# A change to a kernel

A Trainium2 kernel in raw Bass. Each change is traced through the code before it is run; then its result is given, and at the end why.

## The inputs

From the reference program:

~~~python
D_MODEL = 1024
BATCH = 1
SEQ = 1024
DEPTH = 1
DEC_BATCH = 8
DEC_SEQ = 1
PAST_LEN = 2048
PAGE_SIZE = 128
NSA_HEADS = 8
NSA_KV_HEADS = 2
NSA_HPG = NSA_HEADS // NSA_KV_HEADS
HEAD_DIM = 64
CMP_LEN = 32
CMP_STRIDE = 16
CMP_RATIO = CMP_LEN // CMP_STRIDE
CMP_HIDDEN = 256
SEL_BLOCK = 64
SEL_TOPK = 16
WINDOW = 512
Q_BLOCK = 128
SEL_BIG = 1e9
HG_HEADS = 4
HG_DK = 128
HG_DV = 128
HG_CHUNK = 64
REL_BUCKETS = 32
REL_MAX_DIST = 4096
D_FF = ((8 * D_MODEL // 3 + 127) // 128) * 128
CONV_W = 3
DN_ALPHA = (2.0 * DEPTH) ** 0.25
DN_BETA = (8.0 * DEPTH) ** -0.25
LN_EPS = 1e-5
NSA_QW = NSA_HEADS * HEAD_DIM
NSA_KVW = NSA_KV_HEADS * HEAD_DIM
HG_KW = HG_HEADS * HG_DK
HG_VW = HG_HEADS * HG_DV
IN_SIZES = (NSA_QW,) + (NSA_KVW,) * 6 + (3 * NSA_HEADS, HG_KW, HG_KW, HG_VW, HG_VW, 2 * D_MODEL)
D_IN = sum(IN_SIZES)
kernel_name = "nsa_hgrn2_parallel_deepnorm_adaln_step"
~~~

The reference program's inputs, by name, type and shape:

~~~text
x_prompt: float32 [1, 1024, 1024]
x_sample: float32 [8, 1, 1024]
cache_cmp_k: float32 [1, 160, 128, 2, 64]
cache_cmp_v: float32 [1, 160, 128, 2, 64]
cache_sel_k: float32 [1, 160, 128, 2, 64]
cache_sel_v: float32 [1, 160, 128, 2, 64]
cache_win_k: float32 [1, 8, 512, 2, 64]
cache_win_v: float32 [1, 8, 512, 2, 64]
state_hgrn: float32 [1, 8, 4, 128, 128]
state_ffn_conv: float32 [1, 8, 2, 2816]
page_table: int32 [8, 16]
c_prompt: float32 [1, 1024]
c_sample: float32 [8, 1024]
rel_table: float32 [32, 8]
hg_lower_bounds: float32 [2, 512]
w_ada: float32 [1, 1024, 6144]
b_ada: float32 [1, 6144]
w_in: float32 [1, 1024, 5400]
cmp_w1: float32 [1, 2, 2048, 256]
cmp_b1: float32 [1, 2, 256]
cmp_w2: float32 [1, 2, 256, 64]
cmp_b2: float32 [1, 2, 64]
cmp_pe: float32 [1, 2, 32, 64]
w_nsa_o: float32 [1, 512, 1024]
hg_norm_w: float32 [1, 128]
w_hg_o: float32 [1, 512, 1024]
w_out: float32 [1, 1024, 1024]
ln1_g: float32 [1, 1024]
ln1_b: float32 [1, 1024]
w_up: float32 [1, 1024, 2816]
w_gate: float32 [1, 1024, 2816]
conv_w: float32 [1, 3, 2816]
conv_b: float32 [1, 2816]
w_down: float32 [1, 2816, 1024]
ln2_g: float32 [1, 1024]
ln2_b: float32 [1, 1024]
~~~

## The kernel

This version passes the check below. Parts that the changes do not touch are left out, as marked.

~~~python
from contextlib import ExitStack
import math
import numpy as np
import concourse.bass as bass
from concourse import mybir
ALU = mybir.AluOpType
ACT = mybir.ActivationFunctionType
AX = mybir.AxisListType
F32 = mybir.dt.float32
F32R = mybir.dt.float32r
I32 = mybir.dt.int32
U32 = mybir.dt.uint32
P = 128
D = 1024
KD = D // P
L = 1024
NT = L // P
NB = 8
T = L + NB
PAST = 2048
HEADS, KV, HD = 8, 2, 64
HPG = HEADS // KV
GD = KV * HD
STRIDE, CLEN = 16, 32
HID = 256
# ... lines 26 to 28 left out
CH = 128
NCD = CH - 1
NCP = L // STRIDE - 1
# ... lines 32 to 49 left out
    half = BUCKETS // 2
# ... lines 51 to 86 left out
def build(nc, a, o):
# ... lines 88 to 90 left out
    def sem(name):
        if name in stores:
            return stores[name]
        held.append(nc.alloc_semaphore(name))
        return held[-1]
# ... lines 96 to 99 left out
    def sb(where, name, shape, dt=F32, side=None):
        return where.enter_context(nc.sbuf_tensor(name, shape, dt, side=side))
    with ExitStack() as ctx:
        PS = ctx.enter_context(nc.psum_tensor("PS", [P, 8, 512], F32))
        m = {}
        m["ident"] = sb(ctx, "ident", [P, P])
        m["adaT"] = sb(ctx, "adaT", [P, 6 * KD, NB + 1])
        m["epsc"] = sb(ctx, "epsc", [P, 1])
        m["cT"] = sb(ctx, "cT", [P, KD, 32])
# ... lines 109 to 129 left out
                    m["Qz"] = sb(dec, "Qz", [P, NB * 72], side="right")
                    m["Qd"] = sb(dec, "Qd", [P, NB * HEADS], side="right")
                    m["rows"] = sb(dec, "cache_rows", [P, NB], I32, side="right")
# ... lines 133 to 166 left out
    def __init__(self, eng, sem, n=0):
        self.eng, self.sem, self.n = eng, sem, n
# ... lines 169 to 174 left out
    def then(self, ins):
        self(ins)
        self.wait()
LATE = (4, 5, 6, 7, 8, 9, 10, 11)
def modulation_and_norm(nc, a, o, m, PS, sem):
    ident, adaT, hTh, hTl, epsc, cT, bT, gsum = (m[x] for x in ("ident", "adaT", "hTh", "hTl", "epsc", "cT", "bT", "gsum"))
    w_dram = a["w_ada"][0].rearrange("(k p) n -> p k n", p=P)
    consts_in, c_in, x_in = sem("m_consts_in"), sem("m_c_in"), [sem("m_x_in0"), sem("m_x_in1")]
    WR = 3
    w_in = [sem(f"m_w_in{i}") for i in range(WR)]
# ... lines 185 to 189 left out
    with ExitStack() as st:
        def sb(name, shape, dt=F32):
            return st.enter_context(nc.sbuf_tensor(name, shape, dt))
# ... lines 193 to 195 left out
        arow = sb("ada_rows", [P, 2, 512])
# ... lines 197 to 202 left out
        rows = [P] * NT + [NB]
# ... lines 204 to 350 left out
class SplitWeights:
    def __init__(self, nc, st, sem, name, width):
        self.raw = st.enter_context(nc.sbuf_tensor(name + "_raw", [P, 2, 4, width], F32))
# ... lines 354 to 381 left out
def products(pe, PS, events, weights, mm_done, even_read, odd_read, h_in=()):
    unit = -1
    for e, (u, left, right, rows, cols) in enumerate(events):
# ... lines 385 to 397 left out
def project_attention(nc, a, o, m, PS, sem):
    kv, qT, ksT, kwT, bg, ident = (m[x] for x in ("kv", "qT", "ksT", "kwT", "bg", "ident"))
    w_dram = a["w_in"][0].rearrange("(k p) n -> p k n", p=P)
    mm_done, spilled = sem("pa_mm_done"), sem("pa_spilled")
    even_read, odd_read, kT_done, kT_read, stored = (sem("pa_" + x) for x in ("even_read", "odd_read", "kT_done", "kT_read", "stored"))
    with ExitStack() as st:
        UW = 2 * GD + 3 * HEADS
        weights = SplitWeights(nc, st, sem, "w_att", UW)
        units = [(Z_KC, 2 * GD), (Z_KS, 2 * GD), (Z_KW, UW), (Z_Q, 2 * GD), (Z_Q + P, 2 * GD)]
# ... lines 407 to 418 left out
        KVQ = 3 * (NT + 1)
        block = st.enter_context(nc.Block())
        @block.sync
        def _(sp):
            for u, (z0, cols) in enumerate(units):
                for s in range(2):
                    weights.room(sp, 2 * u + s)
                    if z0 < Z_KC:
                        wq = weights.raw[:, s, :, 0:cols].rearrange("p k (j g c) -> p k j g c", j=2, g=KV)
                        for g in range(KV):
                            for k in range(4):
                                src = w_dram[:, 4 * s + k, z0 + 256 * g:z0 + 256 * g + P].rearrange("p (j c) -> p j c", j=2)
# ... lines 431 to 471 left out
        def read(eng, e, done):
            eng.wait_ge(mm_done, e + 1)
            r, cols = events[e][3:]
            src = PS[0:r, e % 8, 0:cols]
            if eng is nc.scalar:
                ins = eng.activation(dst[e], src, ACT.Copy, scale=1.0 if e < KVQ else QSCALE)
            elif e < KVQ:
                ins = eng.tensor_copy(dst[e], src)
            else:
                ins = eng.tensor_scalar(dst[e], src, QSCALE, None, ALU.mult)
# ... lines 482 to 510 left out
def compress(nc, a, o, m, PS, sem):
    ident, kcT, vc, kcTp, vcp, Qz, Qd, qT, rowsI = (m[x] for x in ("ident", "kcT", "vc", "kcTp", "vcp", "Qz", "Qd", "qT", "rows"))
    adaT, cT, bT, gsum = (m[x] for x in ("adaT", "cT", "bT", "gsum"))
    wa_in, wa_done, wa_read, wa_back, wa_added = (sem("cp_wa_" + x) for x in ("in", "done", "read", "back", "added"))
    caches = [a[x][0].rearrange("n (c s) g d -> (n c) (s g d)", s=STRIDE) for x in ("cache_cmp_k", "cache_cmp_v", "cache_sel_k")]
    loads, units = [], []
    for which in range(2):
        for pr in range(NB // 2):
            units.append((which, pr, (len(loads), len(loads) + 1)))
            loads += [(which, 2 * pr), (which, 2 * pr + 1)]
# ... lines 521 to 541 stand in the diff
        b1R = sb("b1_rows", [4, P])
# ... lines 543 to 563 stand in the diff
            sp.dma_start(part[:, :], a["c_pagepart"][:, :]).then_inc(pt_in, 16)
            sp.dma_start(cpart[:, :], a["c_chunkpart"][:, :]).then_inc(pt_in, 16)
# ... lines 566 to 568 left out
            for g in range(KV):
                sp.dma_start(b2k[HD * g:HD * g + HD, :], a["cmp_b2"][0, 0].rearrange("(d x) -> d x", x=1)).then_inc(small_in, 16)
                sp.dma_start(b2v[:, g, :], a["cmp_b2"][0, 1:2, :].to_broadcast([P, HD])).then_inc(small_in, 16)
# ... lines 572 to 607 stand in the diff
            pe.wait_ge(idx_ready, 1)
            pe.matmul(PS[:, 7, 0:NB], part[:, :], ptF[:, :], start=True, stop=True).then_inc(idx_mm, 1)
            pe.wait_ge(small_in, 16 * 9)
            pe.transpose(PS[:, 6, 0:32], peR[:, :], ident[0:32, 0:32])
            pe.transpose(PS[:, 6, 32:36], b1R[:, :], ident[0:4, 0:4]).then_inc(small_mm, 1)
            def late_rows(n):
                pe.wait_ge(wa_in, 16 * (n + 1))
                pe.wait_ge(hb_ready, n // (len(LATE) // 2) + 1)
                if n:
                    pe.wait_ge(wa_added, n)
# ... lines 618 to 624 stand in the diff
                for j in range(4):
                    last = pe.matmul(PS[:, 7, 9 * j:9 * j + 9], arow[:, P * j:P * j + P], gsum[:, :], start=True, stop=True)
                last.then_inc(wa_back, 1)
# ... lines 628 to 670 stand in the diff
                            last = pe.matmul(PS[HD * g:HD * g + HD, 6, 0:nb * nc_], w2[:, 0, hh, :], h[:, hh, :, g, :],
                                             start=hh == 0, stop=hh == 1)
                    else:
                        for b in range(nb):
                            for hh in range(2):
                                last = pe.matmul(PS[0:nc_, 6, GD * b + HD * g:GD * b + HD * g + HD], h[:, hh, b, g, :],
                                                 w2[:, 1, hh, :], start=hh == 0, stop=hh == 1)
                last.then_inc(l2_done, 1)
            for n in units[0][2]:
                chunk_transposes(pe, n)
            for u in range(NU):
                if u + 1 < NU:
                    for n in units[u + 1][2]:
                        chunk_transposes(pe, n)
# ... lines 685 to 752 stand in the diff
                if u + 1 < NU and n == units[u + 1][2][-1]:
# ... lines 754 to 760 stand in the diff
            v.wait_ge(pt_in, 48)
            v.tensor_copy(ptF[:, :], ptI[:, :]).then_inc(idx_ready, 1)
            own(v.memset(kcTp[:, :], 0.0))
            own(v.memset(vcp[:, :], 0.0))
            own.then(v.memset(Qz[:, :], 0.0))
# ... lines 766 to 776 left out
            v.wait_ge(idx_mm, 1)
            v.tensor_scalar(rowsI[:, :], PS[:, 7, 0:NB], 8.0, cpart[:, 0:1], ALU.mult, ALU.add).then_inc(idx_ready, 1)
# ... lines 779 to 786 stand in the diff
                v.wait_ge(l2_done, u + 1)
                if which == 0:
                    d = kcTp[:, 0:NCP] if pr is None else kcT[:, 2 * pr:2 * pr + 2, :]
                    s = PS[:, 6, 0:nb * nc_]
                    s = s if pr is None else s.rearrange("p (b n) -> p b n", b=nb)
                    v.tensor_scalar(d, s, b2k[:, 0:1], None, ALU.add).then_inc(l2_read, 1)
                else:
                    d = vcp[0:NCP, :].unsqueeze(1) if pr is None else vc[0:NCD, 2 * pr:2 * pr + 2, :]
# ... lines 795 to 805 stand in the diff
                    t0 = 4 * LATE[n]
                    v.wait_ge(wa_back, n + 1)
                    v.tensor_tensor(adaT[:, t0:t0 + 4, :], PS[:, 7, 0:36].rearrange("p (t n) -> p t n", n=9),
                                    bT[:, t0:t0 + 4, None].to_broadcast([P, 4, 9]), ALU.add).then_inc(wa_added, 1)
# ... lines 810 to 825 stand in the diff
    R = NB * HEADS
    NF = PAST // SELB - 2
    B_WIN, B_CMP, B_NEW = PAST, PAST + WIN, PAST + WIN + NCD
# ... lines 829 to 835 left out
    with ExitStack() as st:
        def sb(name, shape, dt=F32):
            return st.enter_context(nc.sbuf_tensor(name, shape, dt))
# ... lines 839 to 863 left out
        I = sb("imp_group", [R, PAST // SELB])
        G = sb("rank_gt", [R, NF, NF])
# ... lines 866 to 973 left out
        def _(v):
# ... lines 975 to 1011 left out
            mine = I[:, 1:NF + 1].unsqueeze(2).to_broadcast([R, NF, NF])
# ... lines 1013 to 1054 left out
def prompt_attention(nc, a, o, m, PS, sem):
    ident, kv, ksT, kwT, bg, kcTp, vcp, qT, oT = (m[x] for x in ("ident", "kv", "ksT", "kwT", "bg", "kcTp", "vcp", "qT", "oT"))
# ... lines 1057 to 1065 left out
    def tiles(i):
        return [("s", k) for k in range(i + 1)] + [("w", k) for k in window(i)] + [("c", 0)]
    groups, first = [], []
    for n, (j, i) in enumerate(steps):
        for g in range(KV):
            first.append(len(groups))
            mine = tiles(i)
# ... lines 1073 to 1078 left out
     o_scaled, o_added, pool_own, c_clear) = (sem("pt_" + x) for x in (
         "tab_in", "oh_in", "tab_ready", "rev_mm", "rev_read", "rev_out", "dve", "qk_done", "scored", "exp_done", "coef_done", "spread_done", "tr_done",
         "even_read", "odd_read", "pv_done", "o_scaled", "o_added", "pool_own", "c_clear"))
    toep_in, h_in = [sem("pt_toep_in0"), sem("pt_toep_in1")], sem("pt_h_in")
    with ExitStack() as st:
        def sb(name, shape, dt=F32):
            return st.enter_context(nc.sbuf_tensor(name, shape, dt))
# ... lines 1086 to 1096 left out
        cT = sb("coef_T", [P, 3, P])
# ... lines 1098 to 1333 left out
    iv, ohT, qh, kk, lf, fd, ident = (m[x] for x in ("iv", "ohT", "qh", "kk", "lf", "fd", "ident"))
    w_dram = a["w_in"][0].rearrange("(k p) n -> p k n", p=P)
    h_in = [sem(f"ph_h_in{n}") for n in range(3)]
    mm_done, even_read, odd_read, lb_in, lb_mm, lb_ready, lb_exp, dve, sig_done, f_ready = (sem("ph_" + x) for x in (
        "mm_done", "even_read", "odd_read", "lb_in", "lb_mm", "lb_ready", "lb_exp", "dve", "sig_done", "f_ready"))
# ... lines 1339 to 1343 left out
        units = [z + 256 * i for z in (Z_FH, Z_QH, Z_GH, Z_IH) for i in range(2)]
# ... lines 1345 to 1429 left out
    ident, iv, ss, qh, kk, lf = (m[x] for x in ("ident", "iv", "ss", "qh", "kk", "lf"))
# ... lines 1431 to 1436 left out
        def sb(name, shape, dt=F32):
            return st.enter_context(nc.sbuf_tensor(name, shape, dt))
# ... lines 1439 to 1441 left out
        X = sb("X", [P, 3, L])
# ... lines 1443 to 1628 left out
def hgrn_decode(nc, a, o, m, PS, sem):
    ident, iv, ss, qh, kk, fd = (m[x] for x in ("ident", "iv", "ss", "qh", "kk", "fd"))
    (s_in, i_ready, kr_mm, kr_ready, outer_done, dve, new_state, stored, ov_done, ov_read, oT_done, act_own, h_in) = (sem("hd_" + x) for x in (
        "s_in", "i_ready", "kr_mm", "kr_ready", "outer_done", "dve", "new_state", "stored", "ov_done", "ov_read", "oT_done", "act_own", "h_in"))
    with ExitStack() as st:
        def sb(name, shape, dt=F32):
            return st.enter_context(nc.sbuf_tensor(name, shape, dt))
# ... lines 1636 to 1698 left out
def hgrn_norm(nc, a, o, m, PS, sem):
    ident, iv, ss, ohT, epsc = (m[x] for x in ("ident", "iv", "ss", "ohT", "epsc"))
    w_in, sd_done, dve, scaled, normed, tr_done, read, h_in = (sem("hn_" + x) for x in ("w_in", "sd_done", "dve", "scaled", "normed", "tr_done", "read", "h_in"))
    with ExitStack() as st:
        nw = st.enter_context(nc.sbuf_tensor("norm_w", [P, DV], F32))
        block = st.enter_context(nc.Block())
        rows = [P] * NT + [NB]
# ... lines 1706 to 1752 left out
def merge_gates(nc, a, o, m, PS, sem):
    G = (m["mix"], m["G1"])
    w_dram = a["w_in"][0].rearrange("(k p) n -> p k n", p=P)
    mm_done, read = sem("mg_mm_done"), sem("mg_read")
    with ExitStack() as st:
        weights = SplitWeights(nc, st, sem, "w_merge", 256)
        block = st.enter_context(nc.Block())
        NU = 2 * D // 256
# ... lines 1761 to 1794 left out
def merge(nc, a, o, m, PS, sem):
    G, G1, src, oh, ol = m["mix"], m["G1"], (m["oT"], m["ohT"]), m["o_hi"], m["o_lo"]
    o_hi, o_low, mm_done, first, second, mixed = (sem("mx_" + x) for x in ("o_hi", "o_low", "mm_done", "first", "second", "mixed"))
    with ExitStack() as st:
        weights = SplitWeights(nc, st, sem, "w_mix", 256)
        block = st.enter_context(nc.Block())
        NU = D // 256
# ... lines 1802 to 1861 left out
def output_projection(nc, a, o, m, PS, sem):
    ident, adaT, mix, epsc, x1, h2h, h2l = (m[x] for x in ("ident", "adaT", "mix", "epsc", "x1", "h2h", "h2l"))
    w_in, x_in, x1_out = ([sem(f"op_{x}{i}") for i in range(n)] for x, n in (("w_in", 4), ("x_in", 2), ("x1_out", 3)))
    (one_in, c_in, gr_mm, gr_read, gb_mm, gb_read, mm_done, res_done, dve, stat_done, std_done, norm_done, scaled, stat2_done, std2_done,
     norm2_done, tr_done, h2_done, h2_dec, h2_hi, h2_lo, pool_own) = (sem("op_" + x) for x in (
         "one_in", "c_in", "gr_mm", "gr_read", "gb_mm", "gb_read", "mm_done", "res_done", "dve", "stat_done", "std_done", "norm_done", "scaled",
         "stat2_done", "std2_done", "norm2_done", "tr_done", "h2_done", "h2_dec", "h2_hi", "h2_lo", "pool_own"))
    rows = [P] * NT + [NB]
    with ExitStack() as st:
        def sb(name, shape, dt=F32):
            return st.enter_context(nc.sbuf_tensor(name, shape, dt))
# ... lines 1873 to 1894 left out
        def _(sp):
# ... lines 1896 to 1899 left out
            for t in range(NT + 1):
                if t >= 2:
                    sp.wait_ge(res_done, t - 1)
                src = a["x_prompt"][0, P * t:P * t + P, :] if t < NT else a["x_sample"][:, 0, :]
# ... lines 1904 to 1936 left out
            def transpose(t):
                r = rows[t]
                pe.wait_ge(norm2_done, t + 1)
                if t >= 2:
                    pe.wait_ge(h2_done, t - 1)
                for k in range(KD):
                    out = PS[:, 4 + 2 * (t % 2) + k // 4, P * (k % 4):P * (k % 4) + r] if t < NT else PS[:, 4, NB * k:NB * k + NB]
                    last = pe.transpose(out, z[0:r, t % 2, P * k:P * k + P], ident[0:r, 0:r])
                last.then_inc(tr_done, 1)
# ... lines 1946 to 1952 left out
        def _(act):
            def modulate(t):
# ... lines 1955 to 1957 left out
                for k in range(KD):
                    ins = act.activation(h2[:, t % 2, k, :], PS[:, 4 + 2 * (t % 2) + k // 4, P * (k % 4):P * (k % 4) + P], ACT.Identity,
# ... lines 1960 to 1994 left out
        def _(v):
# ... lines 1996 to 2029 left out
            v.wait_ge(tr_done, NT + 1)
# ... lines 2031 to 2034 left out
def ffn(nc, a, o, m, PS, sem):
    ident, adaT, epsc, x1, h2h, h2l = (m[x] for x in ("ident", "adaT", "epsc", "x1", "h2h", "h2l"))
    RAW, GRP, AR = 3, 3, 4
    raw_in = [sem(f"fu_raw_in{i}") for i in range(RAW)]
# ... lines 2039 to 2045 stand in the diff
                                 "act_hi", "act_lo", "hi_done", "lo_done", "new_read", "stored", "acc_read", "g2_in", "b2_in",
                                 "stat_done", "std_done", "rec_done", "norm_done", "scaled", "pool_own", "last_read"))
# ... lines 2048 to 2051 left out
    rows = [slice(0, P)] * NT + [slice(64, 64 + NB)]
    tiles = [NT] + list(range(NT))
    units = [("up", 0), ("gate", 0)]
# ... lines 2055 to 2061 left out
    NG = len(groups)
# ... lines 2063 to 2073 left out
    BANKS, DQ = 7, 256
    outputs = [(kind, x, n) for kind, x in order for n in range(pieces[kind])]
    at = {out: e for e, out in enumerate(outputs)}
    with ExitStack() as st:
        def sb(name, shape, dt=F32):
            return st.enter_context(nc.sbuf_tensor(name, shape, dt))
        raw = sb("w_raw", [P, RAW, D])
# ... lines 2081 to 2096 left out
        nb = sb("minus_mean", [P, 2])
# ... lines 2098 to 2103 left out
        g2, b2 = raw[:, unit["gate", FT - 1] % RAW, :], raw[:, unit["down", FT - 2] % RAW, :]
# ... lines 2105 to 2119 left out
        def _(sp):
# ... lines 2121 to 2125 left out
            for n, (kind, f) in enumerate(units):
# ... lines 2127 to 2134 left out
                else:
                    src = (up_dram if kind == "up" else gate_dram)[:, :, P * f:P * f + P]
# ... lines 2137 to 2143 left out
            sp.dma_start(g2, a["ln2_g"].to_broadcast([P, D])).then_inc(g2_in, 16)
            raw_free(sp, unit["down", FT - 2])
            sp.dma_start(b2, a["ln2_b"].to_broadcast([P, D])).then_inc(b2_in, 16)
# ... lines 2147 to 2156 stand in the diff
                sp.dma_start(dst, y[rows[t], t, :]).then_inc(stored[n % 2], 16)
            sp.wait_ge(new_stored, 16 * (stores + 3))
            sp.wait_ge(stored[0], 16 * (NT // 2 + 1))
            sp.wait_ge(stored[1], 16 * (NT // 2))
        @block.tensor
        def _(pe):
# ... lines 2163 to 2186 left out
            for kind, x in order:
# ... lines 2188 to 2222 left out
                else:
                    fs = groups[x]
                    wide = 3 if x == NG - 1 else 0
# ... lines 2226 to 2251 left out
        def _(act):
# ... lines 2253 to 2267 left out
            for f in range(FT):
# ... lines 2269 to 2273 left out
                for n, (t0, cols) in enumerate(TP):
# ... lines 2275 to 2277 left out
                    act.activation(up[:, 2 + t0:2 + t0 + cols], PS[:, e % BANKS, 0:cols], ACT.Copy).then_inc(up_read, 1)
                act.activation(upd[:, f, :], PS[:, e % BANKS, cols:cols + NB], ACT.Copy).then_inc(up_read, 1)
                act.wait_ge(conv_done, f + 1)
                act.activation(cv[:, :], cv[:, :], ACT.Gelu_apprx_tanh).then_inc(gelu_done, 1)
                if f + 1 < FT:
                    high("gate", f + 1)
                act.wait_ge(gate_read, 3 * (f + 1))
                act.activation(actd[:, f, :], cv[:, L:T], ACT.Copy).then_inc(actd_done, 1)
                if f >= AR:
# ... lines 2287 to 2292 stand in the diff
                act.activation(sd[q, b:b + 1], mv[q, b, 1:2], ACT.Sqrt, bias=epsc[q, :]).then_inc(std_done, 1)
                act.wait_ge(rec_done, n + 1)
                act.activation(y[q, t, :], y[q, t, :], ACT.Identity, bias=nb[q, b:b + 1], scale=sd[q, b:b + 1]).then_inc(norm_done, 1)
        @block.gpsimd
        def _(pool):
# ... lines 2298 to 2315 left out
            for f in range(FT):
# ... lines 2317 to 2321 left out
                scale_down(f)
                pool.wait_ge(act_hi, f + 1)
                pool.tensor_tensor(r(actl[:, f % AR, :]), cv[:, :], acth[:, f % AR, :], ALU.subtract).then_inc(act_lo, 1)
# ... lines 2325 to 2331 stand in the diff
                else:
# ... lines 2333 to 2341 stand in the diff
            v.wait_ge(c_mm, 1)
            v.tensor_copy(cw[:, :], PS[:, 7, 0:4 * FT]).then_inc(c_read, 1)
            v.tensor_copy(oldT[:, :, :, :].rearrange("p f b j -> p (f b j)"), PS[:, 6, 0:16 * FT]).then_inc(c_read, 1)
# ... lines 2345 to 2381 left out
            for kind, x in order[:-1]:
# ... lines 2383 to 2397 left out
                elif kind == "gates":
                    for half in range(2):
                        e = at[kind, x, half]
                        v.wait_ge(mm_done, e + 1)
                        v.tensor_copy(gB[:, 512 * half:512 * half + 512], PS[:, e % BANKS, :]).then_inc(gate_in, 1)
                elif kind == "down":
                    for n in range(2 * NT):
                        accumulate(x, n // 2, n % 2)
# ... lines 2406 to 2411 stand in the diff
                own.wait()
# ... lines 2413 to 2418 stand in the diff
            v.wait_ge(dec_done, FT)
            v.wait_ge(act_lo, FT)
            v.wait_ge(actd_done, FT)
            for q in range(4):
                v.tensor_copy(drow[:, DQ * q:DQ * q + DQ], PS[32 * q:32 * q + NB, BANKS, 0:DQ]).then_inc(dec_read, 1)
            own(v.tensor_copy(grow, gr[0:NB, :]))
            v.wait_ge(dec_read, 4)
            own.wait()
            own.then(v.tensor_tensor(drow, drow, grow, ALU.mult))
# ... lines 2428 to 2433 stand in the diff
                    continue
                for half in range(2):
                    accumulate(NG - 1, t, half)
                for half in range(2):
# ... lines 2438 to 2449 stand in the diff
    ("sel_v_p", (1, 1, L, KV, HD)), ("win_k_p", (1, 1, WIN, KV, HD)), ("win_v_p", (1, 1, WIN, KV, HD)),
    ("hgrn_p", (1, 1, HH, DK, DV)), ("ffn_conv_p", (1, 1, 2, FF)),
    ("cmp_k_s", (1, NB, 1, KV, HD)), ("cmp_v_s", (1, NB, 1, KV, HD)), ("sel_k_s", (1, NB, 1, KV, HD)),
    ("sel_v_s", (1, NB, 1, KV, HD)), ("win_k_s", (1, NB, WIN, KV, HD)), ("win_v_s", (1, NB, WIN, KV, HD)),
# ... lines 2454 to 2467 left out
~~~

## The check

Each version is built for the chip and then run in the instruction-level simulator with its race detector on. The run must end, and the outputs must be finite and agree with the reference within bounds. A version can fail by a data race, a semaphore race, a deadlock, NaN or inf, wrong values, a read of memory that it has not written, or a refusal by the build. The simulator fills memory that was never written with NaN and refuses most reads of bytes that still belong to an earlier tile.

## Change 1, to the kernel above

~~~diff
--- before.py
+++ after.py
@@ -521,21 +521,26 @@
         units.append((which, None, (len(loads),)))
         loads.append((which, None))
     NU, SEL0 = len(units), len(loads)
-    loads += [(2, b) for b in range(NB)]
+    loads += [(2, b + 4 * x) for b in range(NB // 2) for x in range(2)]
+    FIRST = (0, NU // 2)
     RING = 4
     w_in, small_in, pt_in = [sem("cp_w1_in0"), sem("cp_w1_in1")], sem("cp_small_in"), sem("cp_pages_in")
     raw_in = [sem(f"cp_raw_in{i}") for i in range(RING)]
-    (idx_mm, idx_ready, small_mm, small_ready, hb_mm, hb_ready, q_ready, tr_done, even_read, odd_read,
-     l1_done, gelu_done, l2_done, l2_read, dve, sc_done, hb_row) = (sem("cp_" + x) for x in (
-         "idx_mm", "idx_ready", "small_mm", "small_ready", "hb_mm", "hb_ready", "q_ready", "tr_done", "even_read", "odd_read",
-         "l1_done", "gelu_done", "l2_done", "l2_read", "dve", "sc_done", "hb_row"))
+    (idx_mm, idx_ready, small_mm, pe_ready, hb_ready, q_ready, tr_done, even_read, odd_read, d1_done, d2_done, sum_ready,
+     l1_done, m2_read, summed, gelu_done, l2_done, l2_read, dve, sc_done) = (sem("cp_" + x) for x in (
+         "idx_mm", "idx_ready", "small_mm", "pe_ready", "hb_ready", "q_ready", "tr_done", "even_read", "odd_read", "d1_done", "d2_done",
+         "sum_ready", "l1_done", "m2_read", "summed", "gelu_done", "l2_done", "l2_read", "dve", "sc_done"))
     landed = [16 * (n // RING + 1) for n in range(len(loads))]
     with ExitStack() as st:
         def sb(name, shape, dt=F32):
             return st.enter_context(nc.sbuf_tensor(name, shape, dt))
         raw = sb("raw", [P, RING, STRIDE * GD])
-        XT = sb("XT", [P, 2, 8, 4, P])
-        w1 = sb("w1", [P, 2 * 8, HID])
+        HALF = CH // 2
+        M3 = 4 * HALF + 1
+        X = sb("XT", [P, 2, 3, 8, M3])
+        wbuf = [sb("w1_or_ada0", [P, 2 * 8, HID]), sb("w1_or_ada1", [P, 2 * 8, HID])]
+        wsum = sb("w1_sum", [P, 8, HID])
+        m2 = sb("middle", [P, 2, 4 * HALF])
         w2 = sb("w2", [P, 2, 2, HD])
         H = sb("H", [P, 2, 2, 4 * NCD])
         peR = sb("pe_rows", [32, P])
@@ -543,21 +548,28 @@
         peT = sb("peT", [P, 32])
         b1T = sb("b1T", [P, 4])
         hb = sb("hid_bias", [P, 2, 2])
-        hbR = sb("hid_bias_row", [1, HID])
+        hb0 = sb("hid_bias_half", [P, 2, 2])
         b2k = sb("b2k", [P, 1])
         b2v = sb("b2v", [P, KV, HD])
         ptI = sb("ptI", [16, NB], I32)
         ptF = sb("ptF", [16, NB])
         part = sb("pagepart", [16, P])
         cpart = sb("chunkpart", [P, 1])
-        wa = sb("w_ada_late", [P, KD, 512])
         arow = sb("ada_rows_late", [P, 512])
-        late_at = [u for u in range(NU) if u % (NU // 2)]
+        late_at = [u for u in range(NU) if u % (NU // 2) != NU // 2 - 1]
+        def late_weights(n):
+            return wbuf[1 - n // (len(LATE) // 2)][:, :, :].rearrange("p (k x) n -> p k (x n)", x=2)
         block = st.enter_context(nc.Block())
         def shape(u):
             return (1, NCP + 1, NCP) if units[u][1] is None else (2, CH, NCD)
-        def wide(u):
-            return NCP + 1 if units[u][1] is None else NCD
+        def unit_of(n):
+            return next(u for u in range(NU) if n in units[u][2])
+        def evens(u):
+            return X[:, u % 2, 0], shape(u)[1] // 2
+        def odds(u):
+            return X[:, u % 2, 1], shape(u)[1] // 2
+        def keys(k):
+            return X[:, k // 2 % 2, k % 2].rearrange("p j n -> p (j n)")[:, 0:STRIDE * P]
         @block.sync
         def _(sp):
             sp.dma_start(ptI[:, :], a["page_table"].rearrange("b j -> j b"), allow_slow_non_contiguous=True).then_inc(pt_in, 16)
@@ -572,36 +584,64 @@
             for i in range(2):
                 sp.dma_start(w2[:, i, :, :], a["cmp_w2"][0, i].rearrange("(h p) d -> p h d", p=P)).then_inc(small_in, 16)
             wa_dram = a["w_ada"][0].rearrange("(k p) n -> p k n", p=P)
-            sp.dma_start(w1[:, :, :], a["cmp_w1"][0, 0].rearrange("(t p) n -> p t n", p=P)).then_inc(w_in[0], 16)
+            sp.dma_start(wbuf[0][:, :, :], a["cmp_w1"][0, 0].rearrange("(t p) n -> p t n", p=P)).then_inc(w_in[0], 16)
             for n, ch in enumerate(LATE):
                 if n == len(LATE) // 2:
+                    sp.wait_ge(wa_done, n)
+                    sp.dma_start(wbuf[1][:, :, :], a["cmp_w1"][0, 1].rearrange("(t p) n -> p t n", p=P)).then_inc(w_in[1], 16)
                     sp.wait_ge(l1_done, 2 * (NU // 2))
-                    sp.dma_start(w1[:, :, :], a["cmp_w1"][0, 1].rearrange("(t p) n -> p t n", p=P)).then_inc(w_in[1], 16)
-                if n:
+                elif n:
                     sp.wait_ge(wa_done, n)
-                sp.dma_start(wa[:, :, :], wa_dram[:, :, 512 * ch:512 * ch + 512]).then_inc(wa_in, 16)
+                sp.dma_start(late_weights(n), wa_dram[:, :, 512 * ch:512 * ch + 512]).then_inc(wa_in, 16)
                 sp.wait_ge(wa_in, 16 * (n + 1))
         @block.gpsimd
         def _(pool):
             pool.wait_ge(idx_ready, 2)
-            for n, (which, b) in enumerate(loads):
-                if n >= RING:
-                    pool.wait_ge(tr_done, 4 * (n - RING + 1))
+            def load(n):
+                which, b = loads[n]
                 if b is None:
                     src = o[("cmp_k_p", "cmp_v_p")[which]][0, 0].rearrange("(c s) g d -> c (s g d)", s=STRIDE)
                     pool.dma_start(raw[0:NCP + 1, n % RING, :], src).then_inc(raw_in[n % RING], 16)
                 else:
                     pool.indirect_dma_start(raw[:, n % RING, :], None, caches[which],
                                             bass.IndirectOffsetOnAxis(rowsI[:, b:b + 1], 0)).then_inc(raw_in[n % RING], 16)
+            def later_difference(n):
+                u = unit_of(n)
+                i = units[u][2].index(n)
+                (e, w), (od, _) = evens(u), odds(u)
+                c = slice(2 * i * w, 2 * i * w + 2 * w)
+                e, od = (x[:, :, c].rearrange("p j (g m) -> p j g m", g=KV) for x in (e, od))
+                d = X[:, u % 2, 2, :, 2 * i * (w - 1):2 * (i + 1) * (w - 1)].rearrange("p j (g m) -> p j g m", g=KV)
+                pool.wait_ge(even_read, 2 * (n + 1))
+                pool.wait_ge(odd_read, 2 * (n + 1))
+                pool.tensor_tensor(d, e[:, :, :, 1:w], od[:, :, :, 0:w - 1], ALU.subtract).then_inc(d2_done, 1)
+            def weight_sum(which):
+                pool.wait_ge(w_in[which], 16)
+                if which:
+                    pool.wait_ge(l1_done, 2 * (NU // 2))
+                pool.tensor_tensor(wsum[:, :, :], wbuf[which][:, 0:8, :], wbuf[which][:, 8:16, :], ALU.add).then_inc(sum_ready, 1)
+            for n in range(RING):
+                load(n)
+            for n in range(len(loads)):
+                if n + RING < len(loads):
+                    pool.wait_ge(tr_done, 4 * (n + 1))
+                    load(n + RING)
+                if n < SEL0:
+                    later_difference(n)
+                for which in range(2):
+                    if n == units[FIRST[which]][2][-1]:
+                        weight_sum(which)
         def chunk_transposes(pe, n):
             pe.wait_ge(raw_in[n % RING], landed[n])
             c = NCP + 1 if loads[n][1] is None else CH
             for q in range(4):
-                if n >= 1:
-                    pe.wait_ge(odd_read if q % 2 else even_read, 2 * (n - 1) + q // 2 + 1)
+                G = 4 * n + q
+                if G >= 3:
+                    e = G - 3
+                    pe.wait_ge(odd_read if e % 2 else even_read, e // 2 + 1)
                 for i in range(4):
-                    s = 8 * (q // 2) + 2 * i + q % 2
-                    last = pe.transpose(PS[:, q, P * i:P * i + c], raw[0:c, n % RING, GD * s:GD * s + GD], ident[0:c, 0:c])
+                    s = 8 * (q // 2) + 2 * i + q % 2 if n < SEL0 else 4 * q + i
+                    last = pe.transpose(PS[:, G % 3, P * i:P * i + c], raw[0:c, n % RING, GD * s:GD * s + GD], ident[0:c, 0:c])
                 last.then_inc(tr_done, 1)
         @block.tensor
         def _(pe):
@@ -618,7 +658,7 @@
                 for half in range(2):
                     for q in range(4):
                         k = 4 * half + q
-                        last = pe.matmul(PS[32 * q:32 * q + 32, 7, :], cT[:, k, :], wa[:, k, :], start=half == 0, stop=half == 1)
+                        last = pe.matmul(PS[32 * q:32 * q + 32, 7, :], cT[:, k, :], late_weights(n)[:, k, :], start=half == 0, stop=half == 1)
                 last.then_inc(wa_done, 1)
             def late_back(n):
                 pe.wait_ge(wa_read, n + 1)
@@ -628,43 +668,39 @@
             def layer1(u):
                 which, pr, mine = units[u]
                 nb, c, nc_ = shape(u)
-                if u % (NU // 2) == 0:
+                w = c // 2
+                first = int(u in FIRST)
+                wt = wbuf[which]
+                pe.wait_ge(d1_done, mine[-1] + 1)
+                pe.wait_ge(d2_done, mine[-1] + 1)
+                pe.wait_ge(w_in[which], 16)
+                pe.wait_ge(pe_ready, which + 1)
+                for hh in range(2):
+                    col = slice(P * hh, P * hh + P)
+                    if hh and u in late_at:
+                        late_rows(late_at.index(u))
                     if u:
-                        pe.wait_ge(wa_added, len(LATE) // 2)
-                    pe.wait_ge(w_in[which], 16)
-                    pe.wait_ge(small_ready, 1)
-                    pe.wait_ge(idx_ready, 2)
-                    if which:
-                        pe.wait_ge(hb_ready, 1)
-                    for t in range(16):
-                        last = pe.matmul(PS[0:1, 7, 0:HID], peT[:, 16 * which + t:16 * which + t + 1], w1[:, t, :],
-                                         start=t == 0, stop=t == 15)
-                    last.then_inc(hb_mm, 1)
-                    pe.wait_ge(hb_row, which + 1)
-                    for hh in range(2):
-                        last = pe.transpose(PS[:, 7, 256 + hh:257 + hh], hbR[:, P * hh:P * hh + P], ident[0:1, 0:1])
-                    last.then_inc(hb_mm, 1)
-                pe.wait_ge(even_read, 2 * (mine[-1] + 1))
-                pe.wait_ge(odd_read, 2 * (mine[-1] + 1))
+                        pe.wait_ge(summed, 2 * (u - 1) + hh + 1)
+                    n1, n3 = 2 * nb * w + first, 2 * nb * (w - 1) + first
+                    for j in range(8):
+                        pe.matmul(PS[:, 4 + hh, 0:n1], wt[:, j, col], X[:, u % 2, 0, j, 0:n1], start=j == 0, stop=j == 7)
+                    for j in range(8):
+                        pe.matmul(PS[:, 4 + hh, M3:M3 + n3], wt[:, 8 + j, col], X[:, u % 2, 2, j, 0:n3], start=j == 0, stop=j == 7)
+                    pe.wait_ge(sum_ready, which + 1)
+                    if u or hh:
+                        pe.wait_ge(m2_read, 2 * u + hh)
+                    for j in range(8):
+                        last = pe.matmul(PS[:, 3, 0:2 * nb * w], wsum[:, j, col], X[:, u % 2, 1, j, 0:2 * nb * w], start=j == 0, stop=j == 7)
+                    last.then_inc(l1_done, 1)
                 if u in late_at:
-                    late_rows(late_at.index(u))
-                for hh in range(2):
-                    if hh and u in late_at:
-                        late_back(late_at.index(u))
-                    if u:
-                        pe.wait_ge(gelu_done, 2 * (u - 1) + hh + 1)
-                    for r in range(2):
-                        for j in range(8):
-                            last = pe.matmul(PS[:, 4 + hh, 0:2 * nb * wide(u)], w1[:, 8 * r + j, P * hh:P * hh + P],
-                                             XT[:, u % 2, j, 0:2 * nb, r:r + wide(u)], start=r + j == 0, stop=r + j == 8)
-                    last.then_inc(l1_done, 1)
+                    late_back(late_at.index(u))
             def layer2(u):
                 which, pr, mine = units[u]
                 nb, c, nc_ = shape(u)
                 pe.wait_ge(gelu_done, 2 * u + 2)
                 if u:
                     pe.wait_ge(l2_read, u)
-                h = H[:, u % 2, :, 0:2 * nb * wide(u)].rearrange("p h (b g n) -> p h b g n", b=nb, g=KV)[:, :, :, :, 0:nc_]
+                h = H[:, u % 2, :, 0:2 * nb * nc_].rearrange("p h (b g n) -> p h b g n", b=nb, g=KV)
                 for g in range(KV):
                     if which == 0:
                         for hh in range(2):
@@ -685,68 +721,74 @@
                 layer1(u)
                 if u:
                     layer2(u - 1)
-            chunk_transposes(pe, SEL0)
+            for k in range(2):
+                chunk_transposes(pe, SEL0 + k)
             layer2(NU - 1)
             pe.wait_ge(l2_read, NU)
+            pe.wait_ge(summed, 2 * NU)
+            pe.wait_ge(wa_added, len(LATE))
             pe.wait_ge(q_ready, 1)
-            for b in range(NB):
-                if b + 1 < NB:
-                    chunk_transposes(pe, SEL0 + b + 1)
-                pe.wait_ge(even_read, 2 * (SEL0 + b + 1))
-                pe.wait_ge(odd_read, 2 * (SEL0 + b + 1))
-                KT = XT[:, b % 2].rearrange("p j g n -> p (j g n)")
+            for p_ in range(NB // 2):
+                if p_ + 1 < NB // 2:
+                    for k in range(2):
+                        chunk_transposes(pe, SEL0 + 2 * p_ + 2 + k)
+                pe.wait_ge(even_read, 2 * (SEL0 + 2 * p_ + 2))
+                pe.wait_ge(odd_read, 2 * (SEL0 + 2 * p_ + 2))
                 for n in range(4):
-                    last = pe.matmul(PS[0:NB * HEADS, 4 + n, :], Qz[:, 64 * b:64 * b + 64], KT[:, 512 * n:512 * n + 512],
-                                     start=b == 0, stop=b == NB - 1)
+                    for x in range(2):
+                        b = p_ + 4 * x
+                        last = pe.matmul(PS[32 * x:32 * x + 32, 4 + n, :], Qz[:, 64 * b + 32 * x:64 * b + 32 * x + 32],
+                                         keys(2 * p_ + x)[:, 512 * n:512 * n + 512], start=p_ == 0, stop=p_ == NB // 2 - 1)
                 last.then_inc(sc_done, 1)
+        def copy(eng, odd, d, s):
+            return eng.tensor_copy(d, s) if odd else eng.activation(d, s, ACT.Copy)
         def read_chunks(eng, odd, done):
-            copy = (lambda d, s: eng.tensor_copy(d, s)) if odd else (lambda d, s: eng.activation(d, s, ACT.Copy))
             for n in range(SEL0):
-                u = next(u for u in range(NU) if n in units[u][2])
-                nb, c, _ = shape(u)
+                u = unit_of(n)
+                w = shape(u)[1] // 2
                 i = units[u][2].index(n)
                 if u >= 2:
                     eng.wait_ge(l1_done, 2 * (u - 1))
                 for half in range(2):
-                    q = 2 * half + odd
-                    eng.wait_ge(tr_done, 4 * n + q + 1)
-                    src = PS[:, q, :].rearrange("p (j n) -> p j n", n=P)
+                    G = 4 * n + 2 * half + odd
+                    eng.wait_ge(tr_done, G + 1)
                     for g in range(KV):
-                        ins = copy(XT[HD * odd:HD * odd + HD, u % 2, 4 * half:4 * half + 4, 2 * i + g, 0:c],
-                                   src[HD * g:HD * g + HD, :, 0:c])
+                        src = PS[HD * g:HD * g + HD, G % 3, :].rearrange("p (j n) -> p j n", n=P)[:, :, 0:2 * w].rearrange("p j (m x) -> p j x m", x=2)
+                        d = X[HD * odd:HD * odd + HD, u % 2, 0:2, 4 * half:4 * half + 4, (2 * i + g) * w:(2 * i + g + 1) * w]
+                        ins = copy(eng, odd, d.rearrange("p x j m -> p j x m"), src)
                     ins.then_inc(done, 1)
                 yield n
         def read_keys(eng, odd, done):
-            for b in range(NB):
-                n = SEL0 + b
-                if b < 2:
+            for k in range(NB):
+                n = SEL0 + k
+                if k < 4:
                     eng.wait_ge(l1_done, 2 * NU)
                 else:
-                    eng.wait_ge(sc_done, b - 1)
+                    eng.wait_ge(sc_done, k // 2 - 1)
                 for half in range(2):
                     q = 2 * half + odd
                     eng.wait_ge(tr_done, 4 * n + q + 1)
-                    keys = XT[:, b % 2].rearrange("p j g n -> p (j g n)")[:, 0:STRIDE * P]
-                    d = keys.rearrange("p (h i x n) -> p h i x n", h=2, x=2, n=P)[:, half, :, odd]
-                    s = PS[:, q, :].rearrange("p (i n) -> p i n", n=P)
-                    (eng.tensor_copy(d, s) if odd else eng.activation(d, s, ACT.Copy)).then_inc(done, 1)
+                    copy(eng, odd, keys(k)[:, 512 * q:512 * q + 512], PS[:, (4 * n + q) % 3, :]).then_inc(done, 1)
+                yield k
         @block.scalar
         def _(act):
             def gelu(u):
                 which = units[u][0]
                 nb, c, nc_ = shape(u)
-                if u in late_at:
-                    n = late_at.index(u)
-                    act.wait_ge(wa_done, n + 1)
-                    if n:
-                        act.wait_ge(wa_back, n)
-                    act.activation(arow[:, :], PS[:, 7, :], ACT.Copy).then_inc(wa_read, 1)
-                act.wait_ge(hb_ready, which + 1)
-                if u >= 2:
-                    act.wait_ge(l2_done, u - 1)
                 for hh in range(2):
                     act.wait_ge(l1_done, 2 * u + hh + 1)
-                    act.activation(H[:, u % 2, hh, 0:2 * nb * wide(u)], PS[:, 4 + hh, 0:2 * nb * wide(u)], ACT.Gelu_apprx_tanh,
+                    if u:
+                        act.wait_ge(summed, 2 * (u - 1) + hh + 1)
+                    act.activation(m2[:, hh, 0:nb * c], PS[:, 3, 0:nb * c], ACT.Copy).then_inc(m2_read, 1)
+                    if hh and u in late_at:
+                        n = late_at.index(u)
+                        act.wait_ge(wa_done, n + 1)
+                        if n:
+                            act.wait_ge(wa_back, n)
+                        act.activation(arow[:, :], PS[:, 7, :], ACT.Copy).then_inc(wa_read, 1)
+                    act.wait_ge(summed, 2 * u + hh + 1)
+                    act.wait_ge(hb_ready, 2 * which + hh + 1)
+                    act.activation(H[:, u % 2, hh, 0:2 * nb * nc_], H[:, u % 2, hh, 0:2 * nb * nc_], ACT.Gelu_apprx_tanh,
                                    bias=hb[:, which, hh:hh + 1]).then_inc(gelu_done, 1)
             u = 0
             for n in read_chunks(act, 0, even_read):
@@ -754,7 +796,8 @@
                     gelu(u)
                     u += 1
             gelu(u)
-            read_keys(act, 0, even_read)
+            for _ in read_keys(act, 0, even_read):
+                pass
         @block.vector
         def _(v):
             own = Count(v, dve)
@@ -779,8 +822,35 @@
             v.tensor_copy(Qd[0:1, 0:1], Qd[0:1, 0:1]).then_inc(q_ready, 1)
             v.wait_ge(small_mm, 1)
             own(v.tensor_copy(b1T[:, :], PS[:, 6, 32:36]))
-            v.tensor_copy(peT[:, :], PS[:, 6, 0:32]).then_inc(small_ready, 1)
+            own(v.tensor_copy(peT[:, :], PS[:, 6, 0:32]))
             own.wait()
+            def bias_columns(which):
+                b = FIRST[which] % 2
+                v.tensor_copy(X[:, b, 0, :, 4 * HALF], peT[:, 16 * which:16 * which + 8])
+                v.tensor_copy(X[:, b, 2, :, 4 * (HALF - 1)], peT[:, 16 * which + 8:16 * which + 16]).then_inc(pe_ready, 1)
+            def first_difference(n):
+                u = unit_of(n)
+                i = units[u][2].index(n)
+                (e, w), (od, _) = evens(u), odds(u)
+                c = slice(2 * i * w, 2 * i * w + 2 * w)
+                v.wait_ge(d2_done, n + 1)
+                v.tensor_tensor(e[:, :, c], e[:, :, c], od[:, :, c], ALU.subtract).then_inc(d1_done, 1)
+            def sums(u, hh):
+                which = units[u][0]
+                nb, c, nc_ = shape(u)
+                w = c // 2
+                v.wait_ge(m2_read, 2 * u + hh + 1)
+                if u >= 2:
+                    v.wait_ge(l2_done, u - 1)
+                if u in FIRST:
+                    own.then(v.tensor_tensor(hb0[:, which, hh:hh + 1], PS[:, 4 + hh, 4 * HALF:M3], b1T[:, 2 * which + hh:2 * which + hh + 1], ALU.add))
+                    v.tensor_tensor(hb[:, which, hh:hh + 1], PS[:, 4 + hh, M3 + 4 * (HALF - 1):M3 + 4 * (HALF - 1) + 1],
+                                    hb0[:, which, hh:hh + 1], ALU.add).then_inc(hb_ready, 1)
+                h = H[:, u % 2, hh, 0:2 * nb * nc_].rearrange("p (b n) -> p b n", n=nc_)
+                mid = m2[:, hh, 0:nb * c].rearrange("p (b m) -> p b m", m=w)
+                v.tensor_tensor(h[:, :, 0::2], PS[:, 4 + hh, 0:nb * c].rearrange("p (b m) -> p b m", m=w), mid, ALU.add)
+                v.tensor_tensor(h[:, :, 1::2], PS[:, 4 + hh, M3:M3 + 2 * nb * (w - 1)].rearrange("p (b m) -> p b m", m=w - 1),
+                                mid[:, :, 0:w - 1], ALU.add).then_inc(summed, 1)
             def out(u):
                 which, pr, mine = units[u]
                 nb, c, nc_ = shape(u)
@@ -795,11 +865,6 @@
                     s = PS[0:nc_, 6, 0:nb * GD].rearrange("p (b n) -> p b n", b=nb)
                     b2 = b2v[0:nc_].rearrange("p g d -> p (g d)").unsqueeze(1).to_broadcast([nc_, nb, GD])
                     v.tensor_tensor(d, s, b2, ALU.add).then_inc(l2_read, 1)
-            def hidden_bias(which):
-                v.wait_ge(hb_mm, 2 * which + 1)
-                v.tensor_copy(hbR[:, :], PS[0:1, 7, 0:HID]).then_inc(hb_row, 1)
-                v.wait_ge(hb_mm, 2 * which + 2)
-                v.tensor_tensor(hb[:, which, :], PS[:, 7, 256:258], b1T[:, 2 * which:2 * which + 2], ALU.add).then_inc(hb_ready, 1)
             def late(u):
                 if u in late_at:
                     n = late_at.index(u)
@@ -810,16 +875,23 @@
             for n in read_chunks(v, 1, odd_read):
                 u = next(u for u in range(NU) if n in units[u][2])
                 if n == units[u][2][-1]:
-                    if u in (1, NU // 2 + 1):
-                        hidden_bias(units[u][0])
+                    if u in FIRST:
+                        bias_columns(units[u][0])
+                    for x in units[u][2]:
+                        first_difference(x)
                     if u:
+                        for hh in range(2):
+                            sums(u - 1, hh)
                         late(u - 1)
                     if u >= 2:
                         out(u - 2)
+            for hh in range(2):
+                sums(NU - 1, hh)
             late(NU - 1)
             out(NU - 2)
-            out(NU - 1)
-            read_keys(v, 1, odd_read)
+            for k in read_keys(v, 1, odd_read):
+                if k == 1:
+                    out(NU - 1)
 def decode_attention(nc, a, o, m, PS, sem):
     ident, kv, ksT, kwT, bg, kcT, vc, Qz, Qd, rowsI, oT = (m[x] for x in (
         "ident", "kv", "ksT", "kwT", "bg", "kcT", "vc", "Qz", "Qd", "rows", "oT"))
@@ -2039,7 +2111,8 @@
     stored = [sem("fd_stored0"), sem("fd_stored1")]
     x_in, actd_done, dec_done, w_scaled, gate_in, dec_read = (
         sem("fd_" + x) for x in ("x_in", "actd_done", "dec_done", "w_scaled", "gate_in", "dec_read"))
-    dve_scaled = sem("fd_dve_scaled")
+    high_scaled, high_shifted, g2_copied = sem("fd_high_scaled"), sem("fd_high_shifted"), sem("fd_g2_copied")
+    LO, HI = slice(0, 512), slice(512, D)
     (c_in, c_mm, c_read, dve, mm_done, up_read, conv_done, gelu_done, gate_read, act_hi, act_lo, hi_done, lo_done, new_read, new_stored,
      acc_read, g2_in, b2_in, stat_done, std_done, rec_done, norm_done, scaled, pool_own, last_read) = (
         sem("fu_" + x) for x in ("c_in", "c_mm", "c_read", "dve", "mm_done", "up_read", "conv_done", "gelu_done", "gate_read",
@@ -2147,10 +2220,9 @@
             sp.wait_ge(last_read, 1)
             sp.dma_start(o["ffn_conv_p"][0, 0].rearrange("j (f p) -> (j f) p", p=P), lastR[:, :]).then_inc(new_stored, 16)
             for n, t in enumerate(tiles):
+                sp.wait_ge(scaled, n + 1)
                 if t == NT - 1:
-                    sp.wait_ge(dve_scaled, 1)
-                else:
-                    sp.wait_ge(scaled, n + 1)
+                    sp.wait_ge(high_shifted, 1)
                 dst = o["y_p"][0, P * t:P * t + P, :] if t < NT else o["y_s"][:, 0, :]
                 if n >= 2:
                     sp.wait_ge(stored[n % 2], 16 * (n // 2))
@@ -2287,6 +2359,9 @@
                     down_done(act, group_of[f - AR])
                 act.activation(r(acth[:, f % AR, :]), cv[:, :], ACT.Copy).then_inc(act_hi, 1)
                 high("down", f)
+            act.wait_ge(dec_read, 4)
+            act.wait_ge(g2_in, 16)
+            act.activation(PS[:, BANKS, :], g2[:, HI], ACT.Copy).then_inc(g2_copied, 1)
             for n, t in enumerate(tiles):
                 q, b = rows[t], n % 2
                 act.wait_ge(stat_done, n + 1)
@@ -2325,7 +2400,7 @@
                 low("down", f)
             pool.wait_ge(g2_in, 16)
             pool.wait_ge(b2_in, 16)
-            for n, t in enumerate(tiles[:-1]):
+            for n, t in enumerate(tiles):
                 q = rows[t]
                 if n:
                     pool.wait_ge(scaled, n)
@@ -2333,9 +2408,13 @@
                     pool.wait_ge(lo_done, len(units))
                     pool.wait_ge(act_lo, FT)
                 pool.wait_ge(norm_done, n + 1)
-                pool.tensor_tensor(y[q, t, :], y[q, t, :], g2[q, :], ALU.mult).then_inc(pool_own, 1)
+                pool.tensor_tensor(y[q, t, LO], y[q, t, LO], g2[q, LO], ALU.mult).then_inc(pool_own, 1)
                 pool.wait_ge(pool_own, n + 1)
-                pool.tensor_tensor(y[q, t, :], y[q, t, :], b2[q, :], ALU.add).then_inc(scaled, 1)
+                if t < NT - 1 or t == NT:
+                    pool.wait_ge(high_scaled, n + 1)
+                    pool.tensor_tensor(y[q, t, :], y[q, t, :], b2[q, :], ALU.add).then_inc(scaled, 1)
+                else:
+                    pool.tensor_tensor(y[q, t, LO], y[q, t, LO], b2[q, LO], ALU.add).then_inc(scaled, 1)
         @block.vector
         def _(v):
             own = Count(v, dve)
@@ -2406,6 +2485,10 @@
             def statistics(n, t, half):
                 v.bn_stats(st6[rows[t], n % 2, half, :], y[rows[t], t, 512 * half:512 * half + 512]).then_inc(dve, 1)
                 own.n += 1
+            def scale_high(n, t):
+                q = rows[t]
+                v.wait_ge(norm_done, n + 1)
+                v.tensor_tensor(y[q, t, HI], y[q, t, HI], PS[q, BANKS, :], ALU.mult).then_inc(high_scaled, 1)
             def normalize(n, t):
                 q, b = rows[t], n % 2
                 mv_, sd_, nb_ = mv[q, b], sd[q, b:b + 1], nb[q, b:b + 1]
@@ -2413,6 +2496,8 @@
                 if n >= 2:
                     v.wait_ge(norm_done, n - 1)
                 v.bn_aggr(mv_, st6[q, b]).then_inc(stat_done, 1)
+                if n:
+                    scale_high(n - 1, tiles[n - 1])
                 v.wait_ge(std_done, n + 1)
                 own.then(v.reciprocal(sd_, sd_))
                 v.tensor_scalar(nb_, mv_[:, 0:1], sd_, -1.0, ALU.mult, ALU.mult).then_inc(rec_done, 1)
@@ -2428,6 +2513,7 @@
             own.then(v.scalar_tensor_tensor(ydec, ydec, ALPHA, drow, ALU.mult, ALU.add))
             for half in range(2):
                 statistics(0, NT, half)
+            v.wait_ge(g2_copied, 1)
             normalize(0, NT)
             for n, t in enumerate(tiles):
                 if t == NT:
@@ -2438,12 +2524,10 @@
                     v.wait_ge(acc_read, 2 * NT * (NG - 1) + 2 * t + half + 1)
                     statistics(n, t, half)
                 normalize(n, t)
-            t = NT - 1
-            v.wait_ge(g2_in, 16)
+            scale_high(NT, NT - 1)
+            v.wait_ge(high_scaled, NT + 1)
             v.wait_ge(b2_in, 16)
-            v.wait_ge(norm_done, NT + 1)
-            own.then(v.tensor_tensor(y[:, t, :], y[:, t, :], g2, ALU.mult))
-            v.tensor_tensor(y[:, t, :], y[:, t, :], b2, ALU.add).then_inc(dve_scaled, 1)
+            v.tensor_tensor(y[:, NT - 1, HI], y[:, NT - 1, HI], b2[:, HI], ALU.add).then_inc(high_shifted, 1)
 _OUTS = [
     ("y_p", (1, L, D)), ("y_s", (NB, 1, D)),
     ("cmp_k_p", (1, 1, L, KV, HD)), ("cmp_v_p", (1, 1, L, KV, HD)), ("sel_k_p", (1, 1, L, KV, HD)),
~~~

### Trace

1. Hunks in order.
   - Loads, units, semaphores: sel loads are reordered as `b + 4 * x`. FIRST=(0,5). hb_mm, hb_row and small_ready go; pe_ready, d1_done, d2_done, sum_ready, m2_read and summed come.
   - Buffers: X [P,2,3,8,257], wbuf ×2, wsum, m2, hb0. `wa` and `hbR` go. late_at becomes 0-3 and 5-8.
   - SP: late ada weights share wbuf with w1.
   - Pool: `later_difference` and `weight_sum` sit among the loads.
   - Transposes rotate over banks 0-2.
   - PE layer1: three products per half, in banks 3, 4 and 5. Scores are split over two quadrants.
   - ACT/DVE readers, gelu, `sums`, bias columns, and out(NU-1) moved.
   - FFN: g2's high half is copied to PSUM bank 7. DVE scales HI; Pool scales LO and shifts.

2. Counts. Each `which` has 4 pairs and one single, so NU=10, SEL0=18, 26 loads. Both late_at lists have 8 entries, matching LATE. First-unit shapes: w=64, n1=257, n3=253; 257+253=510 columns, within a 512-column bank. The single unit has w=32, n1=64, n3=62.

3. Algebra. Is the hidden value preserved? Even outputs are W0(e−o)+(W0+W1)o = W0e+W1o. Odd outputs are W1(e₊−o)+(W0+W1)o = W0o+W1e₊. `wsum` adds rows 0:8 and 8:16, the old r=0 and r=1 blocks. `h[:, :, 0::2]` takes 64 of 127 and `1::2` takes 63, matching w and w-1; for nc_=63 they are 32 and 31. H is now packed to nc_, and layer2 reads it with the same packing. Equal up to rounding.

4. Bias. Column 256 of X[..,0] holds peT 0:8 and column 252 of X[..,2] holds peT 8:16; layer1 in FIRST includes both. Results land in bank columns 256 and 257+252=509, the two that `sums` reads. `first_difference` touches only 0:256 and Pool only 0:252, so neither overwrites a bias column. PE waits `pe_ready, which + 1`.

5. PSUM groups. The second `start=True` in bank 4+hh clears the first group's bits. The Trainium skill's PSUM page says such a matmul clears bits over the bank and quadrants, not data; the first group has ended by then, so nothing accumulates wrongly.

6. Transposes. Group G uses bank G%3 and waits for the read of G-3. For G=3, e=0: even_read 1, which is G=0's increment. For G=4, e=1: odd_read 1. Each reader's count after G is G//2+1. ACT and DVE on adjacent G use different banks. Sound.

7. In-place difference. Does DVE overwrite e while Pool reads it? `v.wait_ge(d2_done, n + 1)` precedes it, and Pool waited for both reads of n. X reuse at u≥2 waits l1_done 2(u-1), covering unit u-2; Pool's d write follows those reads. PE waits d1_done and d2_done. Closed.

8. First trip, deadlock? PE transposes loads 0-3, runs layer1(0) hh=0, l1_done=1, then late_rows(0) waits hb_ready 1. ACT has read unit 1, enters gelu(0), copies bank 3, m2_read=1. DVE has read unit 1; its first_difference(3) needs Pool at n=3, which needs tr_done 16, already issued. `sums(0,0)` gives hb_ready 1. PE goes on; hh=1 waits m2_read 1, met. ACT hh=1 gives m2_read 2, then takes wa_done 1 and gives wa_read 1, which late_back(0) awaits. late(0) follows sums(0,1). No cycle.

9. Crossing to `which`=1. Pool at n=10 waits l1_done 10 in weight_sum(1). Loads up to 14 are already issued, and layer1(4) needs transposes only to 10. Its hh=1 needs m2_read 9, from gelu(4) hh=0, after ACT reads unit 5, allowed at l1_done 8. So l1_done reaches 10; sum_ready 2 releases layer1(5). SP loads wbuf[1] after wa_done 4 and late rows 4 into wbuf[0] after l1_done 10; by then `weight_sum(0)`, gated by sum_ready, has finished. late_rows(4) at u=5 waits hb_ready 2, met by sums(0,1), and wa_added 4 from late(3). Fine.

10. Removed waits. The idx_ready wait guarded bank 7; PE now gets that order through raw_in, since Pool waits idx_ready 2 before any load. small_ready guarded bank 6; pe_ready comes after the peT and b1T copies and before layer2. m2 rewriting waits summed of the previous unit; bank 3 rewriting waits m2_read 2u+hh; bank 4+hh waits summed 2(u-1)+hh+1; H waits l2_done u-1. In `sums` only the second tensor_tensor signals; the PSUM page calls the VectorE queue strict FIFO, and the next reader of both is ACT after `summed`.

    One point is open: FIFO alone is queue order. The printed read loops also signal only on the second of two copies, in the checked version too, so this ordering is one that version already relies on.

11. Last unit. After its loop DVE runs sums(9,0), sums(9,1), out(8), then two key reads, then out(9). PE transposes loads 18 and 19 before layer2(9), so those reads can finish. `pe.wait_ge(l2_read, NU)` follows. Summed 20 and wa_added 8 free banks 4, 5 and 7. No cycle.

12. Scores. Load 18+2p+x is sample p+4x. Qz blocks step 72, so sample b's columns sit at 8b within its 64. Samples 0-3 need columns 0-31, samples 4-7 columns 32-63: exactly the slices, into partitions 0 and 32. Each quadrant starts at p_=0. keys(k) covers 2048 of 2056 elements; s=4q+i at 512q keeps the natural order. Rewrites at k=4,5 wait sc_done 1, and k=6,7 wait 2. Sound.

13. Legality. Every new DVE tensor_tensor has at most one PSUM input; Pool operands are all SBUF; patterns have at most three free dimensions. Inputs start at the same partition.

14. Space. Named changes: old 32768+16384+16384+1024=66560; new 49344+32768+8192+2048+16=92368, so growth is 25808 bytes. The resident tensors are left out; the total cannot be formed and stays a residual risk.

15. FFN. Bank 7 is written by ACT after `dec_read` 4, once DVE has read all four decode quarters; `e % BANKS` uses 0-6. DVE's dec_read precedes its g2_copied wait, so no cycle. normalize(n) issues stat_done before scale_high(n-1), whose norm_done n needs only rec_done n, issued earlier. Pool's full shift waits high_scaled n+1. For t=7, n=8, Pool shifts LO and DVE shifts HI after high_scaled 9 and b2_in; SP waits scaled 9 and high_shifted. Decode rows 64:72 of bank 7 are written, since ACT copies all 128 partitions.

16. Weighing. No fault follows from the printed lines. The riskiest new access is the in-place rewrite of e by DVE beside Pool's read, closed by `v.wait_ge(d2_done, n + 1)`. What remains is unseen space and rounding from the difference form. The forecast is a pass.

Verdict before the run: it passes the check (chance of passing: 80 in 100).

### Result

The version passed the check. It also gave the right result on a Trainium2 chip.

## Why change 1 passed

A near version deadlocked:

~~~text
DeadlockException: Deadlock detected!
simulate(): machine quiescent with 40 timeline(s) still parked — deadlock:
  core 0 I-1857: parked on SemWait { wait: SyncWait { sync_type: semaphore, id: 157, ant_name: Some("cp_tr_done"), wait_mode: sem_ge_imm, wait_value: Some(80), wait_reg: None }, receive_overhead_ns: 8 }
  core 0 I-3045: parked on SemWait { wait: SyncWait { sync_type: semaphore, id: 159, ant_name: Some("cp_odd_read"), wait_mode: sem_ge_imm, wait_value: Some(37), wait_reg: None }, receive_overhead_ns: 29 }
~~~

From that version to this one:

~~~diff
--- before.py
+++ after.py
@@ -770,4 +770,5 @@
                     eng.wait_ge(tr_done, 4 * n + q + 1)
                     copy(eng, odd, keys(k)[:, 512 * q:512 * q + 512], PS[:, (4 * n + q) % 3, :]).then_inc(done, 1)
+                yield k
         @block.scalar
         def _(act):
@@ -796,5 +797,6 @@
                     u += 1
             gelu(u)
-            read_keys(act, 0, even_read)
+            for _ in read_keys(act, 0, even_read):
+                pass
         @block.vector
         def _(v):
@@ -888,6 +890,7 @@
             late(NU - 1)
             out(NU - 2)
-            out(NU - 1)
-            read_keys(v, 1, odd_read)
+            for k in read_keys(v, 1, odd_read):
+                if k == 1:
+                    out(NU - 1)
 def decode_attention(nc, a, o, m, PS, sem):
     ident, kv, ksT, kwT, bg, kcT, vc, Qz, Qd, rowsI, oT = (m[x] for x in (
~~~

The place most easily broken is the hand-over to the key reads. PE transposes loads 18 and 19 (`for k in range(2):`) before `layer2(NU - 1)`. Transposes rotate over three banks, so group G waits for the read of G-3. Group 76, the first of load 19, has e=73 and waits odd_read 37, which is DVE's first key read, of load 18.

In the near version DVE ran `out(NU - 1)` first, and that waits l2_done 10, which PE gives only after load 19. The message shows one link of the cycle: the wait on cp_odd_read 37 is PE at group 76, since every other printed wait on that semaphore outside `chunk_transposes` is for an even value. The wait on cp_tr_done 80 is likely Pool before `load(n + RING)` with n=19. The DVE wait on l2_done is not in the two lines shown.

This version makes `read_keys` a generator and runs `out(NU - 1)` at `if k == 1:`. Both key loads are then read before DVE waits for layer2(9), and out(9) still comes before load 20, whose transposes follow `pe.wait_ge(l2_read, NU)`. ACT drains its generator with `pass`. The old kernel transposed only load 18 first, whose waits reached reads of load 17 only, so the early out was safe there. The rule comes from the code; the message confirms the wait.

The trace in hindsight. Step 11 decided it: it orders "two key reads, then out(9)" against loads 18 and 19 ahead of layer2(9). It does not write down that group 76 itself needs odd_read 37, the link that makes the order necessary, although step 6 has the G-3 rule. Step 16 named another access as the riskiest. Step 12's placing of the samples in Qz rests on left-out lines (only its width, NB * 72 = 576 columns, is printed), and step 10's ordering on one signal leans on the earlier version. The pass settles the space doubt of step 14, whose sums 66560, 92368 and 25808 recount correctly. The run on the chip gave the right result too.

To carry over. When a change transposes more loads ahead of a layer through fewer rotating banks, check that the reader's own program order frees those banks before it waits on that layer's result.
